# A change to a kernel

A Trainium2 kernel in Tile for eight cores. Each change is traced through the code before it is run; then its result is given, and at the end why.

## The inputs

From the reference program:

~~~python
D_MODEL = 1024
BATCH = 1
SEQ = 512
DEPTH = 1
CHUNK = 64
N_META = 16
LEAD_PAD = CHUNK - N_META
A_HEADS = 16
A_KV_HEADS = 4
A_GROUP = A_HEADS // A_KV_HEADS
A_HEAD_DIM = 64
WINDOW = 128
WINDOW_CHUNKS = WINDOW // CHUNK
G_HEADS = 8
G_DK = 128
G_DV = 128
CONV_K = 4
FFN_HIDDEN = -(-8 * D_MODEL // (3 * 256)) * 256
ALPHA = (2 * DEPTH) ** 0.25
BETA_INIT = (8 * DEPTH) ** -0.25
A_Q = A_HEADS * A_HEAD_DIM
A_KV = A_KV_HEADS * A_HEAD_DIM
G_QK = G_HEADS * G_DK
G_VW = G_HEADS * G_DV
SPLITS = (A_Q, A_KV, A_KV, G_QK, G_QK, G_VW, G_VW, G_HEADS, G_HEADS, D_MODEL, D_MODEL)
SPLIT_IDX = [int(i) for i in np.cumsum(SPLITS)[:-1]]
PROJ_WIDTH = int(sum(SPLITS))
CONV_CH = 2 * G_QK + G_VW
kernel_name = "hybrid_swa_sink_gdn_gated_merge_deepnorm"
_drawn_inputs = setup_float32
def setup_float32(seed: int = 0) -> dict:
    key = jax.random.key(0)
    ks = jax.random.split(key, 24)
    f32 = jnp.float32
    def nrm(k, shape, scale):
        return jax.random.normal(k, shape, f32) * scale
    dt = jnp.exp(jax.random.uniform(ks[9], (DEPTH, G_HEADS), f32, math.log(1e-3), math.log(1e-1)))
    return {
        'x': nrm(ks[0], (BATCH, SEQ, D_MODEL), 1.0),
        'meta': nrm(ks[1], (N_META, D_MODEL), 1.0),
        'ln_in_g': 1.0 + nrm(ks[2], (D_MODEL,), 0.02),
        'ln_in_b': nrm(ks[3], (D_MODEL,), 0.02),
        'w_in': nrm(ks[4], (DEPTH, D_MODEL, PROJ_WIDTH), D_MODEL ** -0.5),
        'b_in': nrm(ks[5], (DEPTH, PROJ_WIDTH), 0.02),
        'attn_sinks': nrm(ks[6], (DEPTH, A_HEADS), 1.0),
        'conv_w': nrm(ks[7], (DEPTH, CONV_K, CONV_CH), CONV_K ** -0.5),
        'a_log': jnp.log(jax.random.uniform(ks[8], (DEPTH, G_HEADS), f32, 1.0, 16.0)),
        'dt_bias': dt + jnp.log(-jnp.expm1(-dt)),
        'gdn_norm_g': 1.0 + nrm(ks[10], (DEPTH, G_DV), 0.02),
        'w_branch_a': nrm(ks[11], (DEPTH, A_Q, D_MODEL), BETA_INIT * A_Q ** -0.5),
        'w_branch_b': nrm(ks[12], (DEPTH, G_VW, D_MODEL), BETA_INIT * G_VW ** -0.5),
        'w_out': nrm(ks[13], (DEPTH, D_MODEL, D_MODEL), BETA_INIT * D_MODEL ** -0.5),
        'b_out': nrm(ks[14], (DEPTH, D_MODEL), 0.02),
        'ln1_g': 1.0 + nrm(ks[15], (DEPTH, D_MODEL), 0.02),
        'ln1_b': nrm(ks[16], (DEPTH, D_MODEL), 0.02),
        'w_ffn_in': nrm(ks[17], (DEPTH, D_MODEL, 2 * FFN_HIDDEN), D_MODEL ** -0.5),
        'w_ffn_out': nrm(ks[18], (DEPTH, FFN_HIDDEN, D_MODEL), BETA_INIT * FFN_HIDDEN ** -0.5),
        'ln2_g': 1.0 + nrm(ks[19], (DEPTH, D_MODEL), 0.02),
        'ln2_b': nrm(ks[20], (DEPTH, D_MODEL), 0.02),
    }
def setup_float32(seed=0):
    import zlib
    import numpy as np
    out = dict(_drawn_inputs(seed))
    spreads = {}
    factors = {'meta': 4.492,
     'ln_in_b': 2.799,
     'b_in': 8.0,
     'attn_sinks': 200.0,
     'gdn_norm_g': 27.684,
     'b_out': 3.285,
     'ln1_g': 2.746,
     'ln1_b': 2.758,
     'ln2_g': 22.744,
     'ln2_b': 23.696,
     'w_branch_a': 5.884}
    for name, (base, spread) in spreads.items():
        noise = np.random.default_rng([zlib.crc32(name.encode()), seed]).standard_normal(out[name].shape)
        drawn = base * np.exp(spread * noise) if base else spread * noise
        out[name] = __import__('jax').numpy.asarray(drawn.astype(out[name].dtype))
    for name, factor in factors.items():
        out[name] = (out[name] * factor).astype(out[name].dtype)
    return out
def setup_inputs():
    return {k: jnp.asarray(v).astype(jnp.bfloat16) for k, v in setup_float32(0).items()}
~~~

## The kernel

This version passes the check below. Parts that the changes do not touch are left out, as marked.

~~~python
from concourse import mybir
import concourse.bass as bass
BF = mybir.dt.bfloat16
F32 = mybir.dt.float32
AF = mybir.ActivationFunctionType
ALU = mybir.AluOpType
AX = mybir.AxisListType
GROUPS = [list(range(8))]
ALL = ("core_a", "core_b", "hbm")
ALPHA = 2.0 ** 0.25
NEG = -1.0e30
TAGS = {"w_k": ("w2k", 7), "w_v": ("w2k", 7), "w_q": ("w2k", 7), "w_aq": ("w2k", 7), "w_ga": ("w2k", 7), "w_gb": ("w2k", 7), "w_z": ("w2k", 7),
        "Y": ("Y", 4), "TT": ("TT", 4), "Tn": ("Tn", 2), "sg": ("sg", 2),
        "kTth": ("th", 2), "vTth": ("th", 2), "qTth": ("th", 2),
        "wakd": ("a2k", 3), "Qb": ("a2k", 3), "Pe": ("a2k", 3), "Pn": ("a2k", 3), "PT": ("a2k", 3),
        "tg": ("f2k", 2), "xc": ("f2k", 2), "y": ("f2k", 2),
        "w_branch_a": ("w16k", 1), "part": ("w16k", 1), "htk": ("x4k", 1), "act": ("x4k", 1)}
def input_shard_spec():
    return {"w_ffn_out": (None, ALL, None), "x": (None, ALL, None), "meta": (ALL, None), "attn_sinks": (None, ALL),
            "dt_bias": (None, ALL), "a_log": (None, ALL)}
class Timed:
    LAT = {"PE": 0.2, "ACT": 0.15, "DVE": 0.15, "POOL": 0.15}
    def __init__(self, eng, name, clk, cur):
        self.eng, self.name, self.clk, self.cur = eng, name, clk, cur
    def cost(self, op, a, k):
# ... lines 26 to 30 left out
        n = 1
        for d_ in aps[0].shape[1:]:
            n *= d_
        psum = any("PSUM" in str(x.space).upper() for x in aps)
        if self.name == "PE":
            return max(0.036, 0.00053 * n)
        if self.name == "ACT":
            cols = sum(hasattr(k.get(x), "free_size") for x in ("bias", "scale"))
            return 0.085 + 0.00072 * n + 0.093 * cols + (0.075 if "accum_out" in k else 0.0)
        if self.name == "DVE":
            if op == "tensor_reduce":
                n = 432
            return 0.065 + (0.00104 if psum else 0.00055) * n
        if ALU.pow in a:
            return 0.35 + 0.158 * n
        return 0.14 + 0.0019 * n
    def __getattr__(self, op):
        f = getattr(self.eng, op)
        def call(*a, **k):
            r = f(*a, **k)
            start = max(self.clk[self.name], self.cur["ready"])
            self.clk[self.name] = start + self.cost(op, a, k)
            self.cur["fin"] = max(self.cur["fin"], self.clk[self.name] + self.LAT[self.name])
            return r
        return call
def kernel(tc, ins, outs):
    nc = tc.nc
    pid = nc.partition_id()
    with tc.sbuf_pool(name="sb", bufs=1) as sb, tc.psum_pool(name="ps", bufs=8) as psm, tc.manual_schedule():
        build(tc, nc, pid, ins, outs[0], sb, psm)
def build(tc, nc, pid, ins, out, sb, psm):
# ... lines 62 to 64 left out
    V, S, G, PE, LD = Timed(nc.vector, "DVE", clk, cur), Timed(nc.scalar, "ACT", clk, cur), Timed(nc.gpsimd, "POOL", clk, cur), Timed(nc.tensor, "PE", clk, cur), nc.sync
    uid = [0]
    def T(shape, dt=BF, name="t"):
        uid[0] += 1
        if name in TAGS:
            tag, n_ = TAGS[name]
            return sb.tile(shape, dt, name=f"{name}_{uid[0]}", tag=tag, bufs=n_)
        return sb.tile(shape, dt, name=f"{name}_{uid[0]}")
    def P(dt=F32, name="p"):
        uid[0] += 1
        return psm.tile([128, 512 if dt == F32 else 1024], dt, name=f"{name}_{uid[0]}", tag="bank")
    def mm(o, l, r, start=True, stop=True, **kw):
        return PE.matmul(o, l, r, start=start, stop=stop, **kw)
    def after(inst, on):
        tc.add_manual_dep(inst.ins, on.ins.name, mybir.DependencyInfo(mybir.DependencyClass.Sync, mybir.DependencyReason.DATA), reason="hold")
    cps = lambda o_, i_: S.copy(o_, i_)
    cpv = lambda o_, i_: V.tensor_copy(o_, i_)
    hA, hB = T([128, 8, 264], name="hA"), T([128, 8, 264], name="hB")
    rya, rgt, ybr = T([128, 8, 64], name="rya"), T([128, 8, 128], name="rgt"), T([128, 8, 64], name="ybr")
    h1T = [T([128, 8, 256], name="h1T") for _ in range(2)]
    prc = [h[:].rearrange("p r f -> p (r f)")[:, 0:2048].rearrange("p (i c) -> p i c", i=2) for h in (hA, hB)]
    fin = h1T
    hAf = hA[:].rearrange("p r f -> p (r f)")
    hA2 = [hAf[:, i * 1056:(i + 1) * 1056].rearrange("p (r f) -> p r f", r=8) for i in range(2)]
    dsts = {"hA0": hA2[0], "hA1": hA2[1], "hB": hB[:], "rya": rya[:], "rgt": rgt[:], "ybr": ybr[:]}
    flat = [h[:].rearrange("p r f -> p (r f)") for h in h1T]
    for e_ in range(2):
        dsts[f"h10{e_}"] = flat[0][:, e_ * 1024:(e_ + 1) * 1024].rearrange("p (r f) -> p r f", r=8)
    dsts["h11"] = h1T[1][:]
    for i in range(2):
        dsts[f"pr0{i}"] = prc[0][:, i]
    dsts["fi0"] = fin[0][:]
    dsts["pr10"] = prc[1][:, 0]
    for hf in range(2):
        dsts[f"pr11{hf}"] = prc[1][:, 1, hf * 512:(hf + 1) * 512]
    for i in range(2):
        dsts[f"fi1{i}"] = fin[1][i * 64:(i + 1) * 64]
    with tc.collective(replica_groups=GROUPS, shared_outs=list(dsts.values()), sems=len(dsts)) as cc:
        sem = dict(zip(dsts, cc.sems))
        def send(key, src, **pat):
            inc = cc.remote_dma_broadcast_einops(dsts[key], src, remote_sem=sem[key], **pat)
            cc.wait_inc(sem[key], inc, acquire=[dsts[key]])
        xa = T([66, 1024], name="xa")
        rl = T([16, 128], name="rl")
# ... lines 109 to 112 left out
        V.memset(wz[:], 0.0)
        onesb = T([128, 128], BF, "onesb")
        V.memset(onesb[:], 1.0)
        kv = pid // 2
        LD.dma_start(out=xa[0:64, :], in_=ins["x"][0, :, :])
        S.preload_act_table_set("abs_reciprocal_sqrt_and_small")
        S.dma_start(out=xa[64:66, :], in_=ins["meta"][:, :])
        S.dma_start(out=rl[0:8, :], in_=ins["ln_in_g"].rearrange("(k p) -> k p", p=128))
        S.dma_start(out=rl[8:16, :], in_=ins["ln_in_b"].rearrange("(k p) -> k p", p=128))
        S.dma_start(out=r1[:, 66:67], in_=ins["dt_bias"][:, :])
        S.dma_start(out=r1[:, 67:68], in_=ins["a_log"][:, :])
        ident = T([128, 128], BF, "ident")
        G.affine_select(ident[:], onesb[:], pattern=[[-1, 128]], compare_op=ALU.is_equal, fill=0.0, base=0, channel_multiplier=1)
        G.dma_start(out=ra[0:4, :], in_=b_in[0, 1536:1536 + 4096].rearrange("(k c) -> k c", c=1024)[:, bass.ds(pid * 128, 128)])
        G.dma_start(out=ra[4:16, :], in_=ins["conv_w"][0].rearrange("j (k c) -> j k c", c=1024)[:, :, bass.ds(pid * 128, 128)])
        G.dma_start(out=r1[:, 0:64], in_=b_in[0:1, bass.ds(kv * 64 + 1280, 64)])
        with nc.allow_non_contiguous_dma(reason="single values"):
            G.dma_start(out=r1[:, 64:66].unsqueeze(2), in_=b_in[0:1, 5632:5648].rearrange("o (a c) -> o a c", c=8)[:, :, bass.ds(pid, 1)])
        def wsrc(off, width):
            return w_in[0, :, bass.ds(off, width)].rearrange("(k p) c -> p k c", p=128)
        def wload(col0, name):
            t_ = T([128, 8, 128], name=name)
            return t_, LD.dma_start(out=t_[:], in_=wsrc(pid * 128 + col0, 128))
        wv2 = T([128, 8, 66], name="wv2")
        LD.dma_start(out=wv2[:, :, 0:64], in_=wsrc(kv * 64 + 1280, 64))
        for i_ in range(2):
            with nc.allow_non_contiguous_dma(reason="two columns"):
                LD.dma_start(out=wv2[:, :, 64 + i_:65 + i_], in_=wsrc(pid + 5632 + 8 * i_, 1))
            if i_ == 0:
                w_k, _ = wload(2560, "w_k")
        epsa = T([128, 1], F32, "epsa")
        V.memset(epsa[:], 1e-5 / ALPHA ** 2)
        eps5 = T([128, 1], F32, "eps5")
        V.memset(eps5[:], 1e-5)
        mhalf = T([128, 16], F32, "mhalf")
        V.memset(mhalf[:], -0.5)
        mhalf2, mtmp = T([128, 16], F32, "mhalf2"), T([128, 16], F32, "mtmp")
        V.memset(mhalf2[:], 2.0)
# ... lines 151 to 155 left out
        for n_ in "kvq":
# ... lines 157 to 159 left out
        def spin(n, w=512):
            for _ in range(n):
                mm(warm[:, 0:w], wz[:, 0:128], wz[:, 0:w])
# ... lines 163 to 166 left out
        st = T([66, 2, 6], F32, "st")
        for hf in range(2):
            V.bn_stats(st[:, hf, :], xa[:, hf * 512:(hf + 1) * 512])
        mv = T([66, 2], F32, "mv")
        V.bn_aggr(mv[:], st[:])
        lv = T([66, 2], F32, "lv")
        S.activation(lv[:, 1:2], mv[:, 1:2], AF.Abs_reciprocal_sqrt, bias=eps5[0:66, :])
        cl = T([128, 16], F32, "cl")
        V.tensor_copy(cl[:], pl[:, 0:16])
# ... lines 176 to 178 left out
        for k0, k1 in ((0, 2), (2, 4), (4, 8)):
            hf = k0 // 4
            V.tensor_scalar(xn[hf][:, k0 * 128 - hf * 512:k1 * 128 - hf * 512], xa[:, k0 * 128:k1 * 128], mv[:, 0:1], lv[:, 1:2], ALU.subtract, ALU.mult)
            for k in range(k0, k1):
                PE.transpose(px[2 * hf + k % 2][:, k % 4 // 2 * 66:(k % 4 // 2 + 1) * 66], xn[hf][:, k % 4 * 128:(k % 4 + 1) * 128], ident[0:66, 0:66])
            spin(2 if k1 < 8 else 8, 128)
        for k in range(8):
            hf = k // 4
            d_, s_ = hs[hf][:, k % 4, :], px[2 * hf + k % 2][:, k % 4 // 2 * 66:(k % 4 // 2 + 1) * 66]
            if k % 2:
                last_hs = S.activation(d_, s_, AF.Identity, bias=cl[:, 8 + k:9 + k], scale=cl[:, k:k + 1])
            else:
                V.tensor_scalar(d_, s_, cl[:, k:k + 1], cl[:, 8 + k:9 + k], ALU.mult, ALU.add)
        S.preload_act_table_set("natural_log_exp_and_others")
        for i in range(2):
            send(f"hA{i}", hs[0][:, 2 * i:2 * i + 2, :].rearrange("p k t -> p (k t)"), repeat="R p f -> S p R f")
        send("hB", hs[1][:].rearrange("p k t -> p (k t)"), repeat="R p f -> S p R f")
        hv = [h.rearrange("p r (k t) -> p k r t", t=66) for h in (hA2[0], hA2[1], hB[:])]
        def H(k):
            return hv[min(k // 2, 2)][:, k - 2 * min(k // 2, 2)]
        def hall(k):
            return H(k)[:, :, 0:64]
        def hmeta(k):
            return H(k)[:, :, 64:66]
        def htok(k, r_):
            return H(k)[:, r_, 0:64]
        hmr = T([128, 8, 128], name="hmr")
        def hmr_copy(kh):
            k0, n_ = ((0, 2), (2, 2), (4, 4))[kh]
            V.tensor_copy(hmr[:, k0:k0 + n_, :].rearrange("p k (c r m) -> p k c r m", c=8, m=2),
                          hv[kh][:, :, :, 64:66].unsqueeze(2).to_broadcast([128, n_, 8, 8, 2]))
# ... lines 210 to 229 left out
        U = T([128, 128], BF, "U")
        G.affine_select(U[:], onesb[:], pattern=[[1, 128]], compare_op=ALU.is_ge, fill=0.0, base=0, channel_multiplier=-1)
        SL = T([128, 128], BF, "SL")
# ... lines 233 to 235 left out
        def blockdiag(b, name):
            t_ = T([128, 128], BF, name)
            n = 128 // b
            G.affine_select(t_[:].rearrange("p (a b) -> p a b", b=b), onesb[:].rearrange("p (a b) -> p a b", b=b),
                            pattern=[[-b, n], [0, b]], compare_op=ALU.is_ge, fill=0.0, base=0, channel_multiplier=1)
            G.affine_select(t_[:].rearrange("p (a b) -> p a b", b=b), t_[:].rearrange("p (a b) -> p a b", b=b),
                            pattern=[[b, n], [0, b]], compare_op=ALU.is_ge, fill=0.0, base=b - 1, channel_multiplier=-1)
            return t_
# ... lines 244 to 248 left out
        w_q, _ = wload(1536, "w_q")
        w_aq, _ = wload(0, "w_aq")
# ... lines 251 to 259 left out
        w_ga, _ = wload(5648, "w_ga")
        w_gb, _ = wload(6672, "w_gb")
        w_z, _ = wload(4608, "w_z")
# ... lines 263 to 265 left out
        def wfull(name):
            t_ = T([128, 8, 1024], name=name)
            for k in range(0, 8, 2):
                pieces.append(LD.dma_start(out=t_[:, k:k + 2, :], in_=ins[name][0, k * 128:(k + 2) * 128, :].rearrange("(k p) c -> p k c", p=128)))
            return t_
# ... lines 271 to 284 left out
        gb2 = [T([128, 2, 256], name="gb2") for _ in range(2)]
        rows_ = []
        for i_, n_ in enumerate(("g", "b")):
# ... lines 288 to 292 left out
        def half(k, s):
            return H(k)[:, 4 * s:4 * s + 4, :]
        pk2 = [P(name="pk") for _ in range(2)]
        def proj_k_part(s, ks):
            for k in ks:
                mm(pk2[s][:, 0:264], w_k[:, k, :], half(k, s), start=(k == 0), stop=(k == 7))
# ... lines 299 to 315 left out
        for e_ in clk:
            clk[e_] = 0.0
        free = [0.0] * 5
        KEEP = {"m": 0, "f": 1, "d": 2}
        PEN = {0: 0.0, 1: 0.05, 2: 0.1, 3: 0.1, 4: 0.1}
        due = {}
        def spawn(gen, prio, indep=False):
            th_ = dict(gen=gen, prio=prio, indep=indep, ready=cur["fin"], name=gen.__name__)
            r_ = next(gen)
            th_["eng"], th_["cond"] = (r_, None) if isinstance(r_, str) else r_
            threads.append(th_)
        def put(k_, v_=True):
            sh[k_] = v_
            cur["puts"].append(k_)
        def rel(b_, n=1):
            cur["rels"] += [b_] * n
        def B(b_, name, dt=F32):
            free.sort()
            free.pop(0)
            return P(dt, name)
        def got(*keys, bank=None, n=1):
            def cond():
                if any(k_ not in sh_t for k_ in keys):
                    return None
                c_ = max([sh_t[k_] for k_ in keys] + [0.0])
                if bank is not None:
                    if len(free) < n + KEEP[bank]:
                        return None
                    c_ = max(c_, sorted(free)[n - 1])
                return c_
            return cond
        def run():
            while threads:
# ... lines 349 to 377 left out
                else:
                    th_["eng"], th_["cond"] = (r_, None) if isinstance(r_, str) else r_
        def on_act():
            return max(clk["ACT"], cur["ready"]) <= max(clk["DVE"], cur["ready"])
        def cpa(o_, i_):
            (cps if on_act() else cpv)(o_, i_)
        def bc4(c_):
            return c_.unsqueeze(2).to_broadcast([128, 4, 128])
        def r4(p_):
            return p_[:, 0:512].rearrange("p (t c) -> p t c", t=4)
        def tl(a, t):
            return a[:, 16 + t * 128:16 + (t + 1) * 128]
        def evac_half(n_, s, ps, bcol, on_act):
            src = ps[:, 0:264].rearrange("p (r t) -> p r t", t=66)
            d_ = bufs[n_][:, 19 + 256 * s:19 + 256 * (s + 1)].rearrange("p (r t) -> p r t", t=64)
            m_ = bufs[n_][:, 3 + 8 * s:11 + 8 * s].rearrange("p (r t) -> p r t", t=2)
            if on_act:
                S.activation(d_, src[:, :, 0:64], AF.Identity, bias=bcol)
                S.activation(m_, src[:, :, 64:66], AF.Identity, bias=bcol)
            else:
                V.tensor_scalar(d_, src[:, :, 0:64], bcol, None, ALU.add)
                V.tensor_scalar(m_, src[:, :, 64:66], bcol, None, ALU.add)
        def proj_k():
            for s in range(2):
                yield "PE"
                put(f"k{s}", pk2[s])
        def conv_silu(n_, jc, out_, b_, prio):
            th = T([128, 528], name=out_ + "th")
            o_ = T([128, 528], name=out_)
            fin_ = cur["fin"]
            for s in range(2):
                spawn(conv_half(n_, jc, out_, b_, s, th, o_), prio)
                threads[-1]["ready"] = fin_
            sh[out_ + "_"] = o_
            yield "DVE", got(out_ + "0", out_ + "1")
            put(out_, o_)
        def conv_half(n_, jc, out_, b_, s, th, o_):
            c_ = slice(264 * s, 264 * s + 264)
            yield "PE", got(bank=b_)
            p_ = B("f", "pc")
            for j in range(4):
                mm(p_[:, 0:264], dg[:, j * 3 + jc, :], bufs[n_][:, 264 * s + j:264 * s + j + 264], start=(j == 0), stop=(j == 3))
            yield "ACT", got("tbl")
            S.activation(th[:, c_], p_[:, 0:264], AF.Tanh, scale=0.5)
            yield "DVE"
            V.scalar_tensor_tensor(o_[:, c_], th[:, c_], 1.0, p_[:, 0:264], ALU.add, ALU.mult)
            rel("f")
            put(f"{out_}{s}")
        def gbcast(mask, p_):
            for t in range(4):
                sl = slice(t * 128, (t + 1) * 128)
                for i in range(2):
                    mm(p_[:, sl], lah[:, i, t:t + 1].to_broadcast([128, 128]), U[:], start=(i == 0), stop=False)
                mm(p_[:, sl], ident[:], mask[:], start=False)
# ... lines 432 to 495 left out
        def decay_T():
            yield "PE", got("Dm1", bank="f")
            pET = B("f", "pET", BF)
            for t in range(4):
                PE.transpose(pET[:, t * 128:(t + 1) * 128], Dm[:, t, :], ident[:])
            yield "DVE"
            V.tensor_tensor(DmT[:], r4(pET), ident[:].unsqueeze(1).to_broadcast([128, 4, 128]), ALU.add)
            rel("f")
            put("DmT")
# ... lines 505 to 519 left out
        def keys_k():
# ... lines 521 to 553 left out
            NM = T([16, 1, 16], name="NM")
# ... lines 555 to 560 left out
        def k_norm(ve):
            yield "POOL"
            r = T([128, 5], F32, "r")
            G.tensor_tensor(r[:], ve[:], mhalf[:, 0:5], ALU.pow)
            put("r")
            yield "DVE"
            V.scalar_tensor_tensor(cV, beta, 0.5, r[:], ALU.mult, ALU.mult)
            put("cV")
        VK = T([128, 4, 256], name="VK")
# ... lines 570 to 606 left out
        AT = T([128, 4, 128], name="AT")
# ... lines 608 to 640 left out
        wakd = T([128, 8, 128], name="wakd")
# ... lines 642 to 654 left out
        def dense_full(names, who="dense_full"):
            for n_, w, t_ in names:
                due[who] = t_
                yield "PE", got("wakd" if n_ == "ak" else "cb", bank="d")
                p_ = B("d", "p" + n_)
                for k in range(8):
                    if k:
                        due[who] = t_ + k * 0.5
                        yield "PE"
                    mm(p_[:], w[:, k, :], hall(k), start=(k == 0), stop=(k == 7))
                put(n_, p_)
# ... lines 666 to 669 left out
        Qb = T([128, 8, 2, 64], name="Qb")
        sya = T([128, 8, 64], name="sya")
        sgt = T([128, 8, 2, 64], name="sgt")
        def pool_early():
            yield "POOL"
            for b in (8, 16, 32, 64):
                offm[b] = T([128, 128], BF, f"off{b}")
                G.tensor_tensor(offm[b][:], bd[2 * b][:], bd[b][:], ALU.subtract)
            put("offs")
            yield "POOL"
            G.tensor_copy(wakd[:].rearrange("p k (r c) -> p k r c", r=2), w_ak[:].unsqueeze(2).to_broadcast([128, 8, 2, 64]))
            put("wakd")
            yield "POOL"
            G.memset(Qb[:].rearrange("p a b c -> p (a b c)"), 0.0)
            put("Qb0")
        def scale_row():
            yield "POOL", got("Vw")
            G.tensor_scalar(rw[:], rw[:], 1.0 / ALPHA, None, ALU.mult)
            put("rwscaled")
# ... lines 689 to 701 left out
        def meta_keys():
            yield "PE", got("wakd", "cb", bank="f")
            pakm = B("f", "pakm")
            for k in range(8):
                mm(pakm[:, 0:16], wakd[:, k, :], hmeta(k), start=(k == 0), stop=(k == 7))
            mm(pakm[:, 16:18], onesb[0:1, :], r1[:, 68:70])
            yield "DVE"
            V.tensor_scalar(akT[:, 0:16], pakm[:, 0:16], cb[:, 3:4], None, ALU.add)
            for hh in range(2):
                V.tensor_copy(snk[hh * 64:(hh + 1) * 64, :], pakm[hh * 64:(hh + 1) * 64, 16 + hh:17 + hh])
            rel("f")
            put("akm")
        Pe = T([128, 8, 144], name="Pe")
# ... lines 715 to 789 left out
        def branches():
            yield "PE", got("gb", "rya", "ybr", bank="f", n=2)
            for h_ in range(2):
                for gi, (n_, W_, recv) in ((1, ("b", Wb, ybr)), (0, ("a", Wa, rya))):
# ... lines 794 to 801 left out
                    threads[-1]["ready"] = cur["fin"]
        def gated(n_, h_, pb_, gi):
            yield "DVE", got("rgt")
            m_ = mpart.get(h_)
# ... lines 806 to 819 left out
        def residual(e_):
            yield "PE", got("rwscaled", "ybn1" if e_ else "mq0", bank="f")
            pmx[e_] = B("f", "pmx")
            rr_ = [slice(hf * 64, (hf + 1) * 64) for hf in range(2)]
            for hf in range(2):
                mm(pmx[e_][rr_[hf], 0:256], onesb[0:1, 0:64], rw[:, hf * 512 + e_ * 256:hf * 512 + (e_ + 1) * 256], stop=False)
            for j in range(2):
                for hf in range(2):
                    mm(pmx[e_][rr_[hf], j * 128:(j + 1) * 128], hs[hf][:, 2 * e_ + j, 0:64], ident[:], start=False, stop=False)
        def gate_z():
            yield "ACT", got("z", "cb", "tbl")
            pz = sh["z"]
            tz, zb, zs = (T([128, 512], name=x) for x in ("tz", "zb", "zs"))
            S.activation(tz[:], pz[:], AF.Tanh, bias=hb[:, 3:4], scale=0.5)
            yield "DVE"
            V.tensor_scalar(zb[:], pz[:], hb[:, 4:5], hb[:, 5:6], ALU.mult, ALU.add)
            rel("d")
            yield "DVE"
            V.scalar_tensor_tensor(zs[:], tz[:], 1.0, zb[:], ALU.add, ALU.mult)
            put("zs", zs)
        def gates():
            for gi, n_ in enumerate(("ga", "gb")):
                yield "ACT", got(n_, "cb", "tbl")
                tg = T([128, 512], F32, "tg")
                S.activation(tg[:], sh[n_][:], AF.Tanh, bias=hb[:, gi:gi + 1], scale=0.5)
                rel("d")
                yield "DVE"
                V.tensor_scalar(sgt[:, :, gi, :], tg[:].rearrange("p (s c) -> p s c", c=64), 0.5 / ALPHA, 0.5 / ALPHA, ALU.mult, ALU.add)
            send("rgt", sgt[:].rearrange("p s a c -> p s (a c)"), rearrange="R p S f -> S p R f")
            cur["fin"] += 1.2
            put("rgt")
        offm = {}
        def off_blocks(key, R, n, NT):
            b = 8
            while b < R:
                yield "POOL", got("offs")
                o_ = T([R, n, R], name=f"offT{b}")
                G.tensor_tensor(o_[:], NT[:], offm[b][0:R, 0:R].unsqueeze(1).to_broadcast([R, n, R]), ALU.mult)
                put(f"off{key}_{b}", o_)
                b *= 2
        def inverse(key, R, n, Nn, lead):
            I_ = ident[0:R, 0:R]
            W_ = n * R
            cp0, cp1 = (cpv, cps) if lead else (cps, cpv)
            e0 = "DVE"
            def bc(m_):
                return m_[0:R, 0:R].unsqueeze(1).to_broadcast([R, n, R])
            def v3(p_):
                return p_[0:R, 0:W_].rearrange("p (n c) -> p n c", n=n)
            def cols():
                return [(i, slice(i * R, (i + 1) * R)) for i in range(n)]
            def two():
                return B("m", "pi"), B("m", "pi")
# ... lines 873 to 902 left out
            Y, TT = T([R, n, R], name="Y"), T([R, n, R], name="TT")
# ... lines 904 to 907 left out
            while True:
# ... lines 909 to 918 left out
                if not last:
# ... lines 920 to 923 left out
                    TT = TT2
# ... lines 925 to 934 left out
                Y = T([R, n, R], name="Y")
# ... lines 936 to 1008 left out
        amod = T([128, 16], BF, "amod")
        sel = T([128, 2, 32], BF, "sel")
        am64, am32 = T([128, 64], F32, "am64"), T([128, 32], F32, "am32")
        selq = T([128, 4, 64], BF, "selq")
        pair2, pair4 = (T([128, 128], F32, x) for x in ("pair2", "pair4"))
        am8 = T([128, 128], F32, "am8")
        am4, pairq = T([64, 16], F32, "am4"), T([64, 64], F32, "pairq")
        def tail_consts():
# ... lines 1017 to 1019 left out
            for i in range(2):
                V.tensor_copy(sel[:, i, i * 16:(i + 1) * 16], amod[:])
            yield "DVE"
            V.tensor_reduce(am64[:], ident[:].rearrange("p (r a) -> p a r", a=64), axis=AX.X, op=ALU.max)
            V.tensor_scalar(pair2[:].rearrange("p (r a) -> p r a", a=64), am64[:].unsqueeze(1).to_broadcast([128, 2, 64]), 1.0 / 1024, None, ALU.mult)
            yield "DVE"
            yield "DVE"
            V.tensor_scalar(am8[:], bd[8][:], 1.0 / 1024, None, ALU.mult)
            yield "DVE"
            V.tensor_reduce(am32[:], ident[:].rearrange("p (r a) -> p a r", a=32), axis=AX.X, op=ALU.max)
            V.tensor_scalar(pair4[:].rearrange("p (r a) -> p r a", a=32), am32[:].unsqueeze(1).to_broadcast([128, 4, 32]), 1.0 / 1024, None, ALU.mult)
        ybs = T([128, 8, 64], name="ybs")
        def merge_yb():
# ... lines 1033 to 1040 left out
            rel("f")
            send("ybr", ybs[:], rearrange="R p S f -> S p R f")
            cur["fin"] += 1.2
            put("ybr")
        cur.update(ready=0.0, fin=0.0)
        spawn(decay(), 0)
        spawn(proj_k(), 0, indep=True)
        spawn(keys_k(), 0)
        spawn(tail_consts(), 4)
        spawn(dense(), 3, indep=True)
        spawn(dense_full((("z", w_z, 28.0), ("ga", w_ga, 32.0), ("gb", w_gb, 35.0))), 4, indep=True)
        spawn(pool_early(), 0)
        spawn(v_nat(), 1)
# ... lines 1054 to 1067 left out
        for e_ in range(2):
# ... lines 1069 to 1071 left out
        for e_, ks in ((0, range(4)), (1, range(4)), (0, range(4, 6)), (0, range(6, 8)), (1, range(4, 8))):
            for k in ks:
                for hf in range(2):
                    mm(pmx[e_][hf * 64:(hf + 1) * 64, 0:256], mg[:, k, :], Wo[:, k, hf * 512 + e_ * 256:hf * 512 + (e_ + 1) * 256], start=False, stop=(k == 7))
        warm = P(name="warm2")
        xn1 = T([128, 512], BF, "xn1")
        e1 = T([128, 2, 2], F32, "e1")
        for e_ in range(2):
            S.activation(xn1[:, e_ * 256:(e_ + 1) * 256], pmx[e_][:, 0:256], AF.Square, accum_out=e1[:, e_, 1:2])
            V.tensor_reduce(e1[:, e_, 0:1], pmx[e_][:, 0:256], axis=AX.X, op=ALU.add)
        ms1 = P(name="pm1")
        spin(4, 128)
        for e_ in range(2):
            mm(ms1[:, 0:2], pair2[:], e1[:, e_, :], start=(e_ == 0), stop=(e_ == 1))
        rr1 = T([128, 3], F32, "rr1")
        V.tensor_scalar(rr1[:, 0:1], ms1[:, 0:1], ms1[:, 0:1], ms1[:, 1:2], ALU.mult, ALU.subtract)
        S.activation(rr1[:, 2:3], rr1[:, 0:1], AF.Abs_reciprocal_sqrt, bias=epsa[:], scale=-1.0)
        S.preload_act_table_set("silu_and_others")
        xc = [T([128, 256], F32, "xc") for _ in range(2)]
# ... lines 1091 to 1093 left out
        def kk(k):
            return ((k % 4) // 2) * 4 + (k // 4) * 2 + k % 2
        def h1_copy(g, e_):
            src = ph[e_][:, 0:256].rearrange("p (j h t) -> p h j t", j=2, h=2)[:, :, :, g * 32:(g + 1) * 32]
            V.tensor_copy(h1s[g][:, 4 * e_:4 * e_ + 4, :].rearrange("p (h j) t -> p h j t", h=2), src)
            if g == 0:
                send(f"h10{e_}", h1s[0][:, 4 * e_:4 * e_ + 4, :].rearrange("p k t -> p (k t)"), repeat="R p f -> S p R f")
        for e_ in range(2):
            V.scalar_tensor_tensor(xc[e_][:], pmx[e_][:, 0:256], ms1[:, 0:1], gb1[:, 0, e_ * 256:(e_ + 1) * 256], ALU.subtract, ALU.mult)
            if e_:
                h1_copy(0, 0)
            V.scalar_tensor_tensor(xn1[:, e_ * 256:(e_ + 1) * 256], xc[e_][:], rr1[:, 2:3], gb1[:, 1, e_ * 256:(e_ + 1) * 256], ALU.mult, ALU.add)
            for j in range(2):
                PE.transpose(ph[e_][:, j * 128:(j + 1) * 128], xn1[:, (2 * e_ + j) * 128:(2 * e_ + j + 1) * 128], ident[:])
        h1_copy(0, 1)
        for e_ in range(2):
            h1_copy(1, e_)
        send("h11", h1s[1][:].rearrange("p k t -> p (k t)"), repeat="R p f -> S p R f")
        spin(12, 128)
        V.tensor_reduce(am4[:], ident[0:64, 0:64].rearrange("p (t q) -> p t q", q=4), axis=AX.X, op=ALU.max)
        V.tensor_scalar(pairq[:].rearrange("p (t q) -> p t q", q=4), am4[:].unsqueeze(2).to_broadcast([64, 16, 4]), 1.0 / 1024, None, ALU.mult)
        G.memset(selq[:].rearrange("p q f -> p (q f)"), 0.0)
        for q in range(4):
            G.tensor_copy(selq[:, q, :].rearrange("p (t q) -> p t q", q=4)[:, :, q], amod[:])
        h1q = T([128, 2, 2, 64], name="h1q")
        for i in range(2):
            for j in range(2):
                for e_ in range(2):
                    G.tensor_copy(h1q[:, i, j].rearrange("p (t h e) -> p e h t", h=2, e=2)[:, e_],
                                  h1s[1][:].rearrange("p (e h j) t -> p e j h t", h=2, j=2)[:, e_, j, :, i * 16:(i + 1) * 16])
        wfx = T([128, 8, 128], name="wfx")
        act_ = T([128, 2, 3, 256], name="act")
        act = [act_[:, g] for g in range(2)]
        part_ = T([128, 2, 2, 1024], name="part")
        part = [part_[:, g] for g in range(2)]
        h1v = {}
        for k in range(8):
            h1v[0, k] = flat[0][:, (kk(k) // 4) * 1024:(kk(k) // 4 + 1) * 1024].rearrange("p (r k i a) -> p k i r a", r=8, k=4, i=2)[:, kk(k) % 4]
            h1v[1, k] = flat[1].rearrange("p (r k i a) -> p k i r a", r=8, k=8, i=2)[:, kk(k)]
        order = sorted(range(8), key=kk)
        G.tensor_copy(wfx[:, :, 0:96], wfg[:, :, 256:352])
        G.tensor_copy(wfx[:, :, 96:128], wfu[:, :, 320:352])
        def ffn_in(g, f, mid=None, between=None):
            fs = slice(f * 128, f * 128 + 128)
            pgg, puu = P(name="pgg"), P(name="puu")
            def step(p_, w_, n_):
                mm(p_[:, 0:256], w_[:, order[n_], fs], h1v[g, order[n_]], start=(n_ == 0), stop=(n_ == 7))
            early = range(4) if (g, f) == (0, 0) else ()
            for n_ in early:
                step(pgg, wfg, n_)
            for n_ in early:
                step(puu, wfu, n_)
            for n_ in range(len(early), 8):
                step(pgg, wfg, n_)
            sg = T([128, 256], F32, "sg")
            S.activation(sg[:], pgg[:, 0:256], AF.Silu)
            for n_ in range(len(early), 8):
                if n_ == 2 and mid is not None:
                    mid()
                step(puu, wfu, n_)
            if between is not None:
                between()
            V.tensor_tensor(act[g][:, f, :], puu[:, 0:256], sg[:], ALU.mult)
        def ffn_in_rest():
            pgg = [P(name="pgg") for _ in range(2)]
            sg = [T([128, 256], F32, "sg") for _ in range(2)]
            for g in range(2):
                for n_, k in enumerate(order):
                    mm(pgg[g][:, 0:256], wfx[:, k, :], h1v[g, k], start=(n_ == 0), stop=(n_ == 7))
                S.activation(sg[g][0:96, :], pgg[g][0:96, 0:256], AF.Silu)
                V.tensor_tensor(act[g][64:96, 2, :], pgg[g][96:128, 0:256], sg[g][64:96, :], ALU.mult)
            puu = P(name="puu")
            for n_, k in enumerate(order):
                for g in range(2):
                    mm(puu[g * 64:(g + 1) * 64, 0:256], wfu[:, k, 256:320], h1v[g, k], start=(n_ == 0), stop=(n_ == 7))
            for g in range(2):
                V.tensor_tensor(act[g][0:64, 2, :], puu[g * 64:(g + 1) * 64, 0:256], sg[g][0:64, :], ALU.mult)
        def out_mm(p_, g, i, f, cs, start, stop):
            R = 128 if f < 2 else 96
            mm(p_[:, 0:cs.stop - cs.start], act[g][0:R, f, i * 128:(i + 1) * 128], wfo[0:R, f, cs], start=start, stop=stop)
        def evac(e_, d_, s_):
            if e_ == "D":
                V.tensor_scalar(d_, s_, 1.0 / ALPHA, None, ALU.mult)
            else:
                S.activation(d_, s_, AF.Copy, scale=1.0 / ALPHA)
        def halves():
            return [(P(name="pf"), slice(hf * 512, (hf + 1) * 512)) for hf in range(2)]
        def out_first(g, i, fs):
            ps = halves()
            for p_, cs in ps:
                for n_, f in enumerate(fs):
                    out_mm(p_, g, i, f, cs, n_ == 0, False)
            return ps
        def out_last(g, i, f, ps, engines):
            for (p_, cs), e_ in zip(ps, engines):
                out_mm(p_, g, i, f, cs, False, True)
                evac(e_, part[g][:, i, cs], p_[:])
        def res_a():
            pfin = P(name="pfin")
            for q in range(4):
                qs = slice(q * 32, (q + 1) * 32)
                for j in range(2):
                    mm(pfin[qs, j * 128:(j + 1) * 128], h1s[0][:, kk(2 * q + j), :], ident[:], start=(j == 0), stop=False, tile_position=(0, q * 32))
            return pfin
        def sum_a(pfin):
            for i in range(2):
                for q in range(4):
                    mm(pfin[q * 32:(q + 1) * 32, 0:256], sel[:, i, :], prc[0][:, i, q * 256:(q + 1) * 256], start=False, stop=(i == 1), tile_position=(0, q * 32))
        def res_b(i):
            pfin = P(name="pfin")
            for j in range(2):
                mm(pfin[0:64, j * 128:(j + 1) * 128], h1q[:, i, j], ident[:], start=(j == 0), stop=False)
            return pfin
        def sum_b(i, pfin, qs):
            for q in qs:
                mm(pfin[0:64, 0:256], selq[:, q, :], prc[1][:, i, q * 256:(q + 1) * 256], start=False, stop=(q == 3))
        def norm(key, pfin, R, pairm, on_act):
            src = pfin[0:R, 0:256]
            gb = gb2[0 if R == 128 else 1]
            yb_ = T([R, 256], BF, "yb_")
            e_ = T([R, 2], F32, "e")
            S.activation(yb_[:], src, AF.Square, accum_out=e_[:, 1:2])
            V.tensor_reduce(e_[:, 0:1], src, axis=AX.X, op=ALU.add)
            yield
            pm_ = P(name="pmh")
            mm(pm_[0:R, 0:2], pairm[:], e_[:])
            yield
            rr = T([R, 3], F32, "rr")
            V.tensor_scalar(rr[:, 0:1], pm_[0:R, 0:1], pm_[0:R, 0:1], pm_[0:R, 1:2], ALU.mult, ALU.subtract)
            if on_act:
                S.activation(rr[:, 2:3], rr[:, 0:1], AF.Abs_reciprocal_sqrt, bias=epsa[0:R, :], scale=-1.0)
            else:
                V.tensor_scalar(rr[:, 1:2], rr[:, 0:1], -1.0, 1e-5 / ALPHA ** 2, ALU.mult, ALU.add)
                G.tensor_tensor(rr[:, 2:3], rr[:, 1:2], mhalf[0:R, 0:1], ALU.pow)
            y = T([R, 256], F32, "y")
            yield
            V.scalar_tensor_tensor(y[:], src, pm_[0:R, 0:1], gb[0:R, 0, :], ALU.subtract, ALU.mult)
            yield
            V.scalar_tensor_tensor(yb_[:], y[:], rr[:, 2:3], gb[0:R, 1, :], ALU.mult, ALU.add)
            yield lambda: send(key, yb_[:], repeat="R p f -> S p R f")
        for f in range(2):
            ffn_in(0, f)
        ffn_in_rest()
        for i in range(2):
            out_last(0, i, 2, out_first(0, i, (0, 1)), "AD")
            send(f"pr0{i}", part[0][:, i], rearrange="R (S a) c -> S (R a) c")
        ffn_in(1, 0)
        pa_ = res_a()
        na = norm("fi0", pa_, 128, pair4, False)
        sum_a(pa_)
        next(na)
        ffn_in(1, 1, lambda: next(na), lambda: (next(na), next(na)))
        next(na)()
        ps1 = out_first(1, 0, (0, 2))
        out_last(1, 0, 1, ps1, "AA")
        send("pr10", part[1][:, 0], rearrange="R (S a) c -> S (R a) c")
        quarters = [slice(0, 512), slice(512, 768), slice(768, 1024)]
        for cs, e_ in zip(quarters, "DDA"):
            p_ = P(name="pf")
            for f in (0, 2, 1):
                out_mm(p_, 1, 1, f, cs, f == 0, f == 1)
            evac(e_, part[1][:, 1, cs], p_[:, 0:cs.stop - cs.start])
            if cs.start != 512:
                hf = cs.start // 512
                send(f"pr11{hf}", part[1][:, 1, hf * 512:(hf + 1) * 512], rearrange="R (S a) c -> S (R a) c")
        S.preload_act_table_set("abs_reciprocal_sqrt_and_small")
        pb_ = [res_b(i) for i in range(2)]
        warm = P(name="warm3")
        spin(6, 128)
        sum_b(0, pb_[0], range(4))
        n0 = norm("fi10", pb_[0], 64, pairq, True)
        n1 = norm("fi11", pb_[1], 64, pairq, True)
        next(n0)
        sum_b(1, pb_[1], (0, 1))
        sum_b(1, pb_[1], (2, 3))
        next(n1)
        next(n0)
        next(n0)
        next(n0)
        next(n1)
        next(n1)
        next(n0)()
        next(n1)
        next(n1)()
        for q in range(4):
            LD.dma_start(out=out[0].rearrange("(r g t) (q c) -> g q t r c", r=8, g=2, q=4)[0, q], in_=fin[0][q * 32:(q + 1) * 32, :, :])
        for i in range(2):
            (LD if i else nc.scalar).dma_start(out=out[0].rearrange("(r g i t) (q c) -> g i t q r c", r=8, g=2, i=2, q=4)[1, i].rearrange("t q r c -> (t q) r c"), in_=dsts[f"fi1{i}"])
~~~

## The check

Each version is built for the chip and then run in the instruction-level simulator with its race detector on. The run must end, and the outputs must be finite and agree with the reference within bounds. A version can fail by a data race, a semaphore race, a deadlock, NaN or inf, wrong values, a read of memory that it has not written, or a refusal by the build. The simulator fills memory that was never written with NaN and refuses most reads of bytes that still belong to an earlier tile. Tile gives a tile its slot at its first write; tiles of one tag take their slots in the order in which the code first writes them, while other ready work may be reordered; a deadlock over slots is found when the kernel is built.

## Change 1, to the kernel above

~~~diff
--- before.py
+++ after.py
@@ -12,7 +12,7 @@
 TAGS = {"w_k": ("w2k", 7), "w_v": ("w2k", 7), "w_q": ("w2k", 7), "w_aq": ("w2k", 7), "w_ga": ("w2k", 7), "w_gb": ("w2k", 7), "w_z": ("w2k", 7),
         "Y": ("Y", 4), "TT": ("TT", 4), "Tn": ("Tn", 2), "sg": ("sg", 2),
         "kTth": ("th", 2), "vTth": ("th", 2), "qTth": ("th", 2),
-        "wakd": ("a2k", 3), "Qb": ("a2k", 3), "Pe": ("a2k", 3), "Pn": ("a2k", 3), "PT": ("a2k", 3),
+        "rsr": ("rsr", 2), "rss": ("rss", 2), "wakd": ("a2k", 3), "Qb": ("a2k", 3), "Pe": ("a2k", 3), "Pn": ("a2k", 3), "PT": ("a2k", 3),
         "tg": ("f2k", 2), "xc": ("f2k", 2), "y": ("f2k", 2),
         "w_branch_a": ("w16k", 1), "part": ("w16k", 1), "htk": ("x4k", 1), "act": ("x4k", 1)}
 def input_shard_spec():
@@ -83,6 +83,7 @@
     rya, rgt, ybr = T([128, 8, 64], name="rya"), T([128, 8, 128], name="rgt"), T([128, 8, 64], name="ybr")
     h1T = [T([128, 8, 256], name="h1T") for _ in range(2)]
     prc = [h[:].rearrange("p r f -> p (r f)")[:, 0:2048].rearrange("p (i c) -> p i c", i=2) for h in (hA, hB)]
+    rsr = [T([128, n_], F32, "rsr") for n_ in (2, 3)]
     fin = h1T
     hAf = hA[:].rearrange("p r f -> p (r f)")
     hA2 = [hAf[:, i * 1056:(i + 1) * 1056].rearrange("p (r f) -> p r f", r=8) for i in range(2)]
@@ -94,9 +95,11 @@
     for i in range(2):
         dsts[f"pr0{i}"] = prc[0][:, i]
     dsts["fi0"] = fin[0][:]
-    dsts["pr10"] = prc[1][:, 0]
-    for hf in range(2):
-        dsts[f"pr11{hf}"] = prc[1][:, 1, hf * 512:(hf + 1) * 512]
+    PR1 = {"pr10": (0, slice(0, 1024)), "pr110": (1, slice(0, 512)), "pr111": (1, slice(512, 1024))}
+    for n_, (i, cs) in PR1.items():
+        dsts[n_] = prc[1][:, i, cs]
+    for i in range(2):
+        dsts[f"rs{i}"] = rsr[i][:]
     for i in range(2):
         dsts[f"fi1{i}"] = fin[1][i * 64:(i + 1) * 64]
     with tc.collective(replica_groups=GROUPS, shared_outs=list(dsts.values()), sems=len(dsts)) as cc:
@@ -1112,6 +1115,8 @@
         spin(12, 128)
         V.tensor_reduce(am4[:], ident[0:64, 0:64].rearrange("p (t q) -> p t q", q=4), axis=AX.X, op=ALU.max)
         V.tensor_scalar(pairq[:].rearrange("p (t q) -> p t q", q=4), am4[:].unsqueeze(2).to_broadcast([64, 16, 4]), 1.0 / 1024, None, ALU.mult)
+        selm = am64
+        V.tensor_scalar(selm[:].rearrange("p (t q) -> p t q", q=4), amod[:].unsqueeze(2).to_broadcast([128, 16, 4]), 1.0 / 1024, None, ALU.mult)
         G.memset(selq[:].rearrange("p q f -> p (q f)"), 0.0)
         for q in range(4):
             G.tensor_copy(selq[:, q, :].rearrange("p (t q) -> p t q", q=4)[:, :, q], amod[:])
@@ -1125,6 +1130,7 @@
         act_ = T([128, 2, 3, 256], name="act")
         act = [act_[:, g] for g in range(2)]
         part_ = T([128, 2, 2, 1024], name="part")
+        rss = [T([128, n_], F32, "rss") for n_ in (2, 3)]
         part = [part_[:, g] for g in range(2)]
         h1v = {}
         for k in range(8):
@@ -1171,11 +1177,13 @@
         def out_mm(p_, g, i, f, cs, start, stop):
             R = 128 if f < 2 else 96
             mm(p_[:, 0:cs.stop - cs.start], act[g][0:R, f, i * 128:(i + 1) * 128], wfo[0:R, f, cs], start=start, stop=stop)
-        def evac(e_, d_, s_):
-            if e_ == "D":
+        def evac(e_, d_, s_, sum_=None):
+            if e_ == "A":
+                S.activation(d_, s_, AF.Copy, scale=1.0 / ALPHA, **({} if sum_ is None else {"accum_out": sum_}))
+            elif sum_ is None:
                 V.tensor_scalar(d_, s_, 1.0 / ALPHA, None, ALU.mult)
             else:
-                S.activation(d_, s_, AF.Copy, scale=1.0 / ALPHA)
+                V.tensor_scalar(d_, s_, 1.0 / ALPHA, 0.0, ALU.mult, ALU.add, accum_out=sum_)
         def halves():
             return [(P(name="pf"), slice(hf * 512, (hf + 1) * 512)) for hf in range(2)]
         def out_first(g, i, fs):
@@ -1185,9 +1193,9 @@
                     out_mm(p_, g, i, f, cs, n_ == 0, False)
             return ps
         def out_last(g, i, f, ps, engines):
-            for (p_, cs), e_ in zip(ps, engines):
+            for n_, ((p_, cs), e_) in enumerate(zip(ps, engines)):
                 out_mm(p_, g, i, f, cs, False, True)
-                evac(e_, part[g][:, i, cs], p_[:])
+                evac(e_, part[g][:, i, cs], p_[:], rss[i][:, n_:n_ + 1] if g else None)
         def res_a():
             pfin = P(name="pfin")
             for q in range(4):
@@ -1207,74 +1215,91 @@
         def sum_b(i, pfin, qs):
             for q in qs:
                 mm(pfin[0:64, 0:256], selq[:, q, :], prc[1][:, i, q * 256:(q + 1) * 256], start=False, stop=(q == 3))
-        def norm(key, pfin, R, pairm, on_act):
-            src = pfin[0:R, 0:256]
-            gb = gb2[0 if R == 128 else 1]
-            yb_ = T([R, 256], BF, "yb_")
-            e_ = T([R, 2], F32, "e")
+        def norm_a(pfin):
+            src = pfin[:, 0:256]
+            yb_ = T([128, 256], BF, "yb_")
+            e_ = T([128, 2], F32, "e")
             S.activation(yb_[:], src, AF.Square, accum_out=e_[:, 1:2])
             V.tensor_reduce(e_[:, 0:1], src, axis=AX.X, op=ALU.add)
             yield
             pm_ = P(name="pmh")
-            mm(pm_[0:R, 0:2], pairm[:], e_[:])
+            mm(pm_[:, 0:2], pair4[:], e_[:])
             yield
-            rr = T([R, 3], F32, "rr")
-            V.tensor_scalar(rr[:, 0:1], pm_[0:R, 0:1], pm_[0:R, 0:1], pm_[0:R, 1:2], ALU.mult, ALU.subtract)
-            if on_act:
-                S.activation(rr[:, 2:3], rr[:, 0:1], AF.Abs_reciprocal_sqrt, bias=epsa[0:R, :], scale=-1.0)
-            else:
-                V.tensor_scalar(rr[:, 1:2], rr[:, 0:1], -1.0, 1e-5 / ALPHA ** 2, ALU.mult, ALU.add)
-                G.tensor_tensor(rr[:, 2:3], rr[:, 1:2], mhalf[0:R, 0:1], ALU.pow)
-            y = T([R, 256], F32, "y")
+            rr = T([128, 3], F32, "rr")
+            V.tensor_scalar(rr[:, 0:1], pm_[:, 0:1], pm_[:, 0:1], pm_[:, 1:2], ALU.mult, ALU.subtract)
+            V.tensor_scalar(rr[:, 1:2], rr[:, 0:1], -1.0, 1e-5 / ALPHA ** 2, ALU.mult, ALU.add)
+            G.tensor_tensor(rr[:, 2:3], rr[:, 1:2], mhalf[:, 0:1], ALU.pow)
+            y = T([128, 256], F32, "y")
+            V.scalar_tensor_tensor(y[:], src, pm_[:, 0:1], gb2[0][:, 0, :], ALU.subtract, ALU.mult)
             yield
-            V.scalar_tensor_tensor(y[:], src, pm_[0:R, 0:1], gb[0:R, 0, :], ALU.subtract, ALU.mult)
+            V.scalar_tensor_tensor(yb_[:], y[:], rr[:, 2:3], gb2[0][:, 1, :], ALU.mult, ALU.add)
+            send("fi0", yb_[:], repeat="R p f -> S p R f")
             yield
-            V.scalar_tensor_tensor(yb_[:], y[:], rr[:, 2:3], gb[0:R, 1, :], ALU.mult, ALU.add)
-            yield lambda: send(key, yb_[:], repeat="R p f -> S p R f")
+        def norm_b(i, pfin, n_):
+            src = pfin[0:64, 0:256]
+            pm_, pv_ = P(name="pmh"), P(name="pvh")
+            yb_ = T([64, 256], BF, "yb_")
+            rr, y = T([64, 3], F32, "rr"), T([64, 256], F32, "y")
+            mm(pm_[0:64, 0:1], pairq[:], rres[:, i:i + 1], stop=False)
+            for c in range(n_):
+                mm(pm_[0:64, 0:1], selm[:], rsr[i][:, c:c + 1], start=False, stop=(c == n_ - 1))
+            yield
+            S.activation(yb_[:], src, AF.Square, accum_out=rr[:, 1:2])
+            V.tensor_scalar(rr[:, 0:1], pm_[0:64, 0:1], pm_[0:64, 0:1], 1e-5 / ALPHA ** 2, ALU.mult, ALU.subtract)
+            V.scalar_tensor_tensor(y[:], src, pm_[0:64, 0:1], gb2[1][0:64, 0, :], ALU.subtract, ALU.mult)
+            yield
+            mm(pv_[0:64, 0:1], pairq[:], rr[:, 1:2])
+            S.activation(rr[:, 2:3], pv_[0:64, 0:1], AF.Abs_reciprocal_sqrt, bias=rr[:, 0:1], scale=-1.0)
+            V.scalar_tensor_tensor(yb_[:], y[:], rr[:, 2:3], gb2[1][0:64, 1, :], ALU.mult, ALU.add)
+            send(f"fi1{i}", yb_[:], repeat="R p f -> S p R f")
+            yield
         for f in range(2):
             ffn_in(0, f)
         ffn_in_rest()
+        prs = P(name="prs")
+        for i in range(2):
+            for j in range(2):
+                mm(prs[0:64, i:i + 1], h1q[:, i, j], onesb[:, 0:1], start=(j == 0), stop=(j == 1))
+        rres = T([64, 2], F32, "rres")
+        V.tensor_copy(rres[:], prs[0:64, 0:2])
         for i in range(2):
             out_last(0, i, 2, out_first(0, i, (0, 1)), "AD")
-            send(f"pr0{i}", part[0][:, i], rearrange="R (S a) c -> S (R a) c")
+            send(f"pr0{i}", part[0][:, i, 0:1024], rearrange="R (S a) c -> S (R a) c")
         ffn_in(1, 0)
         pa_ = res_a()
-        na = norm("fi0", pa_, 128, pair4, False)
+        na = norm_a(pa_)
         sum_a(pa_)
         next(na)
-        ffn_in(1, 1, lambda: next(na), lambda: (next(na), next(na)))
-        next(na)()
+        ffn_in(1, 1, lambda: next(na), lambda: next(na))
+        next(na)
         ps1 = out_first(1, 0, (0, 2))
         out_last(1, 0, 1, ps1, "AA")
         send("pr10", part[1][:, 0], rearrange="R (S a) c -> S (R a) c")
+        send("rs0", rss[0][:], rearrange="R (S a) c -> S (R a) c")
         quarters = [slice(0, 512), slice(512, 768), slice(768, 1024)]
         for cs, e_ in zip(quarters, "DDA"):
             p_ = P(name="pf")
             for f in (0, 2, 1):
                 out_mm(p_, 1, 1, f, cs, f == 0, f == 1)
-            evac(e_, part[1][:, 1, cs], p_[:, 0:cs.stop - cs.start])
-            if cs.start != 512:
-                hf = cs.start // 512
-                send(f"pr11{hf}", part[1][:, 1, hf * 512:(hf + 1) * 512], rearrange="R (S a) c -> S (R a) c")
+            n_ = quarters.index(cs)
+            evac(e_, part[1][:, 1, cs], p_[:, 0:cs.stop - cs.start], rss[1][:, n_:n_ + 1])
+            if n_ != 1:
+                k_ = f"pr11{min(n_, 1)}"
+                send(k_, part[1][:, 1, PR1[k_][1]], rearrange="R (S a) c -> S (R a) c")
+        send("rs1", rss[1][:], rearrange="R (S a) c -> S (R a) c")
         S.preload_act_table_set("abs_reciprocal_sqrt_and_small")
         pb_ = [res_b(i) for i in range(2)]
         warm = P(name="warm3")
         spin(6, 128)
         sum_b(0, pb_[0], range(4))
-        n0 = norm("fi10", pb_[0], 64, pairq, True)
-        n1 = norm("fi11", pb_[1], 64, pairq, True)
+        n0, n1 = norm_b(0, pb_[0], 2), norm_b(1, pb_[1], 3)
         next(n0)
         sum_b(1, pb_[1], (0, 1))
         sum_b(1, pb_[1], (2, 3))
         next(n1)
-        next(n0)
-        next(n0)
-        next(n0)
-        next(n1)
-        next(n1)
-        next(n0)()
-        next(n1)
-        next(n1)()
+        for _ in range(2):
+            next(n0)
+            next(n1)
         for q in range(4):
             LD.dma_start(out=out[0].rearrange("(r g t) (q c) -> g q t r c", r=8, g=2, q=4)[0, q], in_=fin[0][q * 32:(q + 1) * 32, :, :])
         for i in range(2):
~~~

### Trace

1. The hunks in order.
 - `TAGS` gains `rsr` and `rss`, two slots each.
 - `rsr` is two F32 tiles, `[128, 2]` and `[128, 3]`.
 - `PR1` puts the `pr1` destinations in a table, and `rs0`/`rs1` join `dsts`.
 - `selm = am64` is rewritten from `amod`. `rss` gets two F32 tiles.
 - `evac` and `out_last` take a sum column.
 - `norm` splits into `norm_a` (fi0) and `norm_b` (fi1x).
 - `prs` (a bank) and `rres` hold residual sums. Sends `rs0` and `rs1` are added, and the tail calls are reordered.

2. Destinations. `PR1` gives `prc[1][:, 0, 0:1024]`, `prc[1][:, 1, 0:512]` and `prc[1][:, 1, 512:1024]`, the same bytes as before. `dsts` had hA0, hA1, hB, rya, rgt, ybr, h100, h101, h11, pr00, pr01, fi0, pr10, pr110, pr111, fi10, fi11: 17. It now has 19, and `sems=len(dsts)` follows, so each new destination has its own semaphore. In the quarter loop, n_=0 gives `pr110`, n_=1 sends nothing, and n_=2 gives `pr111`. The names match their slices.

3. Can a peer's `rs` write land on bytes still in use? `rsr` has two tiles under a tag of two slots. No other tile carries that tag, and no local instruction writes it. `send` puts `acquire=[dsts[key]]` on the wait, and the only readers are the `norm_b` matmuls, issued after the sends. That orders them.

4. Is every `rss` byte written before it is sent? With g=1, i=0, "AA": n_=0 writes column 0 and n_=1 column 1 of a two-column tile. For i=1, "DDA" writes columns 0, 1, 2 of a three-column tile, by V, V, S. `rs0` follows both writes and `rs1` all three. For g=0 the argument is None, so the old form stays.

5. Operands of the accumulating evacuation. ACT uses Copy with `accum_out`, and the kernel already accumulates from Square into F32. The Trainium skill's ScalarE table page says the accumulator adds fp32 results along the free dim whichever table is read. The V form takes `mult` with 1/ALPHA, and `add` with 0.0, with an F32 accumulator. The main output is unchanged. The DVE page names an accumulator form of `tensor_scalar`. Output goes to SBUF and PSUM is the single tensor input. The printed code has no earlier V use of it, so some builder risk stays.

6. Do the sums reach the right rows? The pattern "R (S a) c -> S (R a) c" with 128 = 8*16 sends 16 tokens from each sender to partitions R*16+a. That is the layout of `prc[1]`, which `selq` reduces using `amod`. `selm[p, t*4+q] = amod[p, t]/1024`, so for row (t, q) it sums the eight senders and all columns. For i=0, c=0,1 covers columns 0:512 and 512:1024. For i=1, c=0,1,2 covers 512, 256 and 256. Both total 1024 columns.

7. The residual's share. `prs[0:64, i]` is `h1q[:, i, 0]` and `[:, i, 1]` each contracted with ones: 256 features per (t, q) row, the same stationary slices that `res_b` uses. `pairq` then adds the four q rows and divides by 1024. The sum is the mean of exactly what `pfin` holds, apart from bf16 rounding of `part`, since the accumulator adds results before the store. That rounding is small against the spread of the row.

8. Does the second `start` in `prs` destroy the first column? Group i=0 stops before i=1 starts. The PSUM page says `first_mm` clears bits and not data, and column 0 receives no further matmul. `rres` copies both columns afterwards. In `pm_`, one start, then n_ accumulations in one column with stop at c=n_-1: one open group in its own bank.

9. Variance algebra. `rr[:, 0]` = mean*mean - 1e-5/ALPHA². The activation forms |-E[x²] + mean² - eps|, which is var + eps. Before it was |E[x²] - mean² + eps|, so the magnitude is the same. `rr[:, 1]` is written by the Square's accumulator before `pv_` reads it, and `rr[:, 0]` is written before its use as bias. All fp32 matmul operands are paired with fp32, and `h1q` with `onesb` is bf16 with bf16.

10. Two inputs from PSUM? For `y`, `src` is the tensor and `pm_` a pointer scalar; for `rr[:, 0]`, `pm_` is both tensor and pointer scalar. Pointer scalars do not count toward VectorE's one-PSUM-tensor limit. ACT's Square and V's `y` read one bank; Tile serializes that same-bank pair within a tensor.

11. Generators. `norm_a` needs four resumptions: one before `ffn_in(1, 1)`, one in `mid`, one in `between` (reaching `y`), and one after (sending fi0). All four are present. `norm_b` needs three: one single `next` each and two in the loop. The third sends, and the trailing yields prevent StopIteration.

12. Slots. In the tail the banks are two `pfin`, warm3, two `pmh` and two `pvh`: seven of eight, and the `pf` banks free after their evacuations. First writes run pm0, pm1, pv0, pv1. `y` shares two f2k slots: `norm_a`'s is read before fi0, then y0 and y1 take over as earlier ones drain. `prs` comes after `ffn_in_rest`, with few banks live. SBUF gains five small tiles and loses two `e` tiles of the old `norm`, and no larger buffer grows.

13. Could waits form a ring across cores? PE meets the `rs0` reads after the matmuls for `pr10`, `pr110` and `pr111`, and the `rs1` reads later still. Every core's sends need only earlier PE work, so no core's `rs` send depends on its own `rs` read.

14. fi1 overwrites `h1T[1]` on peers. Its `yb_` still depends on `y`, hence on `src`, hence on all cores' `pr1` for that i. Those need `act[1]` whole, so the reads of `h1v[1]` are over. The protection stands although the mean no longer comes from `src`.

15. `selm` overwrites `am64`, whose one printed reader is `pair2` in `tail_consts`, earlier on the same V stream and tracked by Tile. `amod` is also read there. Its defining lines are left out, but `sel` and `selq` fix its role.

16. Nothing found breaks. The riskiest new access is the remote write into `rsr`, closed by its private slots and the acquire on `sem["rs0"]`/`sem["rs1"]`. What remains is the builder's acceptance of the V accumulator form and of 8- and 12-byte rows. A pass is expected.

Verdict before the run: it passes the check (chance of passing: 80 in 100).

### Result

The version passed the check.

## Why change 1 passed

A near version produced NaN or inf:

~~~text
concourse.bass_interp.WorkerFailure: Worker process crashed during simulation: 1 (exit code 1), 2 (exit code 1), 3 (exit code 1), 4 (exit code 1), 6 (exit code 1), 7 (exit code 1), 8 (exit code 1)
Worker 1 raised bass_rust.NonfiniteError: part_355_1565 has 1 nan elements, 0.006079766536964981%
(The other workers' errors are in this exception's `raised`, and on stderr.)
~~~

From that version to this one (the hunks that bear on the fault; 2 others are left out):

~~~diff
--- before.py
+++ after.py
@@ -83,5 +83,6 @@
     rya, rgt, ybr = T([128, 8, 64], name="rya"), T([128, 8, 128], name="rgt"), T([128, 8, 64], name="ybr")
     h1T = [T([128, 8, 256], name="h1T") for _ in range(2)]
-    prc = [h[:].rearrange("p r f -> p (r f)")[:, 0:2 * w_].rearrange("p (i c) -> p i c", i=2) for h, w_ in ((hA, 1024), (hB, 1032))]
+    prc = [h[:].rearrange("p r f -> p (r f)")[:, 0:2048].rearrange("p (i c) -> p i c", i=2) for h in (hA, hB)]
+    rsr = [T([128, n_], F32, "rsr") for n_ in (2, 3)]
     fin = h1T
     hAf = hA[:].rearrange("p r f -> p (r f)")
@@ -95,7 +96,9 @@
         dsts[f"pr0{i}"] = prc[0][:, i]
     dsts["fi0"] = fin[0][:]
-    PR1 = {"pr10": (0, slice(0, 1028)), "pr110": (1, slice(0, 512)), "pr111": (1, slice(512, 1030))}
+    PR1 = {"pr10": (0, slice(0, 1024)), "pr110": (1, slice(0, 512)), "pr111": (1, slice(512, 1024))}
     for n_, (i, cs) in PR1.items():
         dsts[n_] = prc[1][:, i, cs]
+    for i in range(2):
+        dsts[f"rs{i}"] = rsr[i][:]
     for i in range(2):
         dsts[f"fi1{i}"] = fin[1][i * 64:(i + 1) * 64]
@@ -1127,5 +1130,6 @@
         act_ = T([128, 2, 3, 256], name="act")
         act = [act_[:, g] for g in range(2)]
-        part_ = T([128, 2, 2, 1032], name="part")
+        part_ = T([128, 2, 2, 1024], name="part")
+        rss = [T([128, n_], F32, "rss") for n_ in (2, 3)]
         part = [part_[:, g] for g in range(2)]
         h1v = {}
@@ -1181,6 +1185,4 @@
             else:
                 V.tensor_scalar(d_, s_, 1.0 / ALPHA, 0.0, ALU.mult, ALU.add, accum_out=sum_)
-        def row_sums(a, i, n):
-            return a[:, i, 1024:1024 + 2 * n].bitcast(F32)
         def halves():
             return [(P(name="pf"), slice(hf * 512, (hf + 1) * 512)) for hf in range(2)]
@@ -1194,5 +1196,5 @@
             for n_, ((p_, cs), e_) in enumerate(zip(ps, engines)):
                 out_mm(p_, g, i, f, cs, False, True)
-                evac(e_, part[g][:, i, cs], p_[:], row_sums(part[1], i, 2)[:, n_:n_ + 1] if g else None)
+                evac(e_, part[g][:, i, cs], p_[:], rss[i][:, n_:n_ + 1] if g else None)
         def res_a():
             pfin = P(name="pfin")
@@ -1241,5 +1243,5 @@
             mm(pm_[0:64, 0:1], pairq[:], rres[:, i:i + 1], stop=False)
             for c in range(n_):
-                mm(pm_[0:64, 0:1], selm[:], row_sums(prc[1], i, n_)[:, c:c + 1], start=False, stop=(c == n_ - 1))
+                mm(pm_[0:64, 0:1], selm[:], rsr[i][:, c:c + 1], start=False, stop=(c == n_ - 1))
             yield
             S.activation(yb_[:], src, AF.Square, accum_out=rr[:, 1:2])
@@ -1273,5 +1275,6 @@
         ps1 = out_first(1, 0, (0, 2))
         out_last(1, 0, 1, ps1, "AA")
-        send("pr10", part[1][:, 0, 0:1028], rearrange="R (S a) c -> S (R a) c")
+        send("pr10", part[1][:, 0], rearrange="R (S a) c -> S (R a) c")
+        send("rs0", rss[0][:], rearrange="R (S a) c -> S (R a) c")
         quarters = [slice(0, 512), slice(512, 768), slice(768, 1024)]
         for cs, e_ in zip(quarters, "DDA"):
@@ -1280,8 +1283,9 @@
                 out_mm(p_, 1, 1, f, cs, f == 0, f == 1)
             n_ = quarters.index(cs)
-            evac(e_, part[1][:, 1, cs], p_[:, 0:cs.stop - cs.start], row_sums(part[1], 1, 3)[:, n_:n_ + 1])
+            evac(e_, part[1][:, 1, cs], p_[:, 0:cs.stop - cs.start], rss[1][:, n_:n_ + 1])
             if n_ != 1:
                 k_ = f"pr11{min(n_, 1)}"
                 send(k_, part[1][:, 1, PR1[k_][1]], rearrange="R (S a) c -> S (R a) c")
+        send("rs1", rss[1][:], rearrange="R (S a) c -> S (R a) c")
         S.preload_act_table_set("abs_reciprocal_sqrt_and_small")
         pb_ = [res_b(i) for i in range(2)]
~~~

The place most easily broken is the storage of the row sums. They are fp32, and the payload `part` is bf16. The passing version keeps them in `rss = [T([128, n_], F32, "rss") for n_ in (2, 3)]`, pushes them alone with `send("rs0", rss[0][:], ...)`, and receives them in F32 `rsr`. Every access then has the dtype of the value.

The near version put the sums inside `part_ = T([128, 2, 2, 1032], name="part")` through `a[:, i, 1024:1024 + 2 * n].bitcast(F32)`, and sent them as bf16 columns with `part[1][:, 0, 0:1028]`. Each fp32 word read as two bf16 elements has a low half of arbitrary bits; eight ones in its exponent field with a nonzero fraction make a NaN.

The message fits. One element in 0.006079766536964981% is one in 16448, which is 16 * 1028: the 16 partitions that "(S a)" gives one receiver, times the 1028 columns of `pr10`. The rule comes from the message: the simulator refuses nonfinite elements in the dtype of the access. That the bad element is a low half is likely; the message names no column. A chip copying bytes would likely carry the sums intact (not run).

`rsr` has its own semaphores, and `acquire=[dsts[key]]` orders the `norm_b` reads behind the counts.

The trace in hindsight. The forecast was right. No step that bears on the result is false; step 5 misplaces a source, since the SBUF and PSUM pages, not the DVE page, name an accumulator form of `tensor_scalar`. Steps 3, 4 and 6 decided it: private F32 tiles, every column written before the send, and row sums that land in the layout `selm` reduces. The trace never asked what would happen if the sums rode in bf16 `part`, so the risk shown by the near version was closed only implicitly, by the F32 tiles noted in steps 1 and 4. Recounted: 17 then 19 destinations, four resumptions of `norm_a`, three of each `norm_b`, and seven tail banks all hold. Step 15 rested partly on left-out lines for `amod`. Step 7 extended the ScalarE accumulator rule to the V evacuation as a guess. The pass settles, for this checker, the doubts of steps 5 and 16: the V accumulator form and the 8- and 12-byte rows are accepted.

To carry over. When fp32 statistics travel with a bf16 payload, check the dtype under which each send reads them: fp32 bits viewed as bf16 can be NaN to this checker, while separate F32 tiles are not exposed to that.
